# A change to a kernel

A Trainium2 kernel in raw Bass. Each change is traced through the code before it is run; then its result is given, and at the end why.

## The inputs

From the reference program:

~~~python
D_MODEL = 1024
BATCH = 1
SEQ = 512
DEPTH = 2
GRID_W = 64
CTX_LEN = 256
N_MIXERS = 4
GROUP_WIDTH = D_MODEL // N_MIXERS
MIX_WIDTH = N_MIXERS * GROUP_WIDTH
HEAD_DIM = 64
D_FF = 4 * D_MODEL
EPS = 1e-6
NEG_INF = -1e30
ROPE_BASE = 10000.0
DA_HEADS = GROUP_WIDTH // HEAD_DIM
DA_QK_DIM = HEAD_DIM // 2
DA_V_DIM = HEAD_DIM
DA_Q_BLOCK = 128
HG_HEADS = 4
HG_DK = GROUP_WIDTH // HG_HEADS
HG_DV = GROUP_WIDTH // HG_HEADS
HG_CHUNK = 64
NA_HEADS = GROUP_WIDTH // HEAD_DIM
NA_KH = 8
NA_KW = 16
NA_Q_BLOCK_W = 16
NA_BAND_W = 2 * NA_KW
SW_HEADS = GROUP_WIDTH // HEAD_DIM
SW_KV_HEADS = 2
SW_GROUPS = SW_HEADS // SW_KV_HEADS
SW_WINDOW = 128
SW_BLOCK = 128
IN_SIZES = (GROUP_WIDTH, GROUP_WIDTH, GROUP_WIDTH,
            GROUP_WIDTH, GROUP_WIDTH, GROUP_WIDTH, GROUP_WIDTH, GROUP_WIDTH,
            GROUP_WIDTH, GROUP_WIDTH, GROUP_WIDTH,
            SW_HEADS * HEAD_DIM, SW_KV_HEADS * HEAD_DIM, SW_KV_HEADS * HEAD_DIM)
IN_COLS = sum(IN_SIZES)
def setup_inputs(seed: int = 0) -> dict:
    key = jax.random.key(seed)
    ks = jax.random.split(key, 24)
    def nrm(k, shape, s):
        return s * jax.random.normal(k, shape, jnp.float32)
    def gain(k, shape):
        return 1.0 + 0.02 * jax.random.normal(k, shape, jnp.float32)
    L = DEPTH
    return {
        'x': nrm(ks[0], (BATCH, SEQ, D_MODEL), 1.0),
        'c': nrm(ks[1], (BATCH, D_MODEL), 1.0),
        'ctx': nrm(ks[2], (BATCH, CTX_LEN, D_MODEL), 1.0),
        'c_ctx': nrm(ks[3], (D_MODEL,), 1.0),
        'w_mod': nrm(ks[4], (L, D_MODEL, 6 * D_MODEL), 0.5 * D_MODEL ** -0.5),
        'b_mod': nrm(ks[5], (L, 6 * D_MODEL), 0.01),
        'norm1_g': gain(ks[6], (L, D_MODEL)),
        'norm2_g': gain(ks[7], (L, D_MODEL)),
        'w_in': nrm(ks[8], (L, D_MODEL, IN_COLS), D_MODEL ** -0.5),
        'w_out': nrm(ks[9], (L, MIX_WIDTH, D_MODEL), MIX_WIDTH ** -0.5),
        'da_q_gain': gain(ks[10], (L, DA_QK_DIM)),
        'da_k_gain': gain(ks[11], (L, DA_QK_DIM)),
        'da_lambda': nrm(ks[12], (L, 4, DA_QK_DIM), 0.1),
        'da_sub_gain': gain(ks[13], (L, DA_V_DIM)),
        'hg_lb_logits': nrm(ks[14], (L, 2, GROUP_WIDTH), 0.5),
        'hg_out_gain': gain(ks[15], (L, HG_DV)),
        'na_q_gain': gain(ks[16], (L, HEAD_DIM)),
        'na_k_gain': gain(ks[17], (L, HEAD_DIM)),
        'na_rpb': nrm(ks[18], (L, NA_HEADS, 2 * NA_KH - 1, 2 * NA_KW - 1), 0.1),
        'sw_q_gain': gain(ks[19], (L, HEAD_DIM)),
        'sw_k_gain': gain(ks[20], (L, HEAD_DIM)),
        'sw_sink': nrm(ks[21], (L, SW_HEADS), 1.0),
        'w_ff1': nrm(ks[22], (L, D_MODEL, D_FF), D_MODEL ** -0.5),
        'w_ff2': nrm(ks[23], (L, D_FF, D_MODEL), D_FF ** -0.5),
    }
def setup_inputs(seed=0):
    import zlib
    import numpy as np
    out = dict(_drawn_inputs(seed))
    spreads = {}
    factors = {'norm1_g': 8.0,
     'norm2_g': 4.432,
     'da_q_gain': 8.0,
     'da_k_gain': 8.0,
     'da_lambda': 3.409,
     'da_sub_gain': 64.0,
     'hg_out_gain': 8.0,
     'na_q_gain': 8.0,
     'na_k_gain': 8.0,
     'na_rpb': 23.101,
     'sw_q_gain': 8.0,
     'sw_k_gain': 8.0,
     'sw_sink': 8.0}
    for name, (base, spread) in spreads.items():
        noise = np.random.default_rng([zlib.crc32(name.encode()), seed]).standard_normal(out[name].shape)
        drawn = base * np.exp(spread * noise) if base else spread * noise
        out[name] = jnp.asarray(drawn.astype(out[name].dtype))
    for name, factor in factors.items():
        out[name] = (out[name] * factor).astype(out[name].dtype)
    return out
~~~

## The kernel

This version passes the check below. Parts that the changes do not touch are left out, as marked.

~~~python
import math
from contextlib import ExitStack
import numpy as np
import concourse.bass as bass
from concourse import mybir
F32 = mybir.dt.float32
F32R = mybir.dt.float32r
U8 = mybir.dt.uint8
ALU = mybir.AluOpType
ACT = mybir.ActivationFunctionType
AX = mybir.AxisListType
P = 128
# ... lines 13 to 16 left out
DEPTH = 2
# ... lines 18 to 46 left out
def shape_constants():
# ... lines 48 to 56 left out
    for hd, cp, cc, cs in ((32, C_P32, C_CA, C_SA), (64, C_P64, C_CS, C_SS)):
# ... lines 58 to 63 left out
        f[:, cs:cs + LAT] = np.sin(ang)
# ... lines 65 to 90 left out
SEG_MAJOR = (("out", 0, 3), ("ff2", 0, 3, 3), ("ff1", 0, 0, 0), ("prj", 0, "NAq"),
             ("out", 1, 3), ("ff1", 1, 0, 0), ("prj", 1, "NAk"))
MOD_COL = (0, 1, 0, 0)
norm_segs = lambda l, which: (2, 3) if which == 2 and l == DEPTH - 1 else (1, 0)
def chunks_of(u):
    l = u[1]
    lat_only = l == DEPTH - 1
    if u[0] == "mod":
        return ["row", "turn"]
    if u in SEG_MAJOR:
        return [(ct, s) for s in norm_segs(u[1], 1 if u[0] in ("prj", "ff2") else 2) for ct in range(2)]
    if u[0] == "outB":
        return [(k, s) for k in range(2 * OUT_SPLIT) for s in range(1 if lat_only else 2)]
    if u[0] in ("outA", "out", "ff1", "ff2"):
        return [(ct, s) for ct in range(2) for s in range(1 if lat_only else 2)]
    if u[2] in ("DAv", "HGi"):
        return [("tok", tt) for tt in range(6)]
    if lat_only and u[2] in ("NAq", "SWq", "DAq", "HGg", "HGq"):
        return [(ct, 0) for ct in range(2)]
    return [(ct, s) for ct in range(2) for s in range(2)]
def fill_plan():
# ... lines 112 to 114 left out
    for l in range(DEPTH):
        tiles = 6 if l < DEPTH - 1 else 4
        for m, names, n in (("NA", ("SWq", "SWkv"), 2 * tiles), ("SW", ("DAq", "DAk", "DAv"), 2 * tiles),
                            ("DA", ("HGq", "HGi"), 4 * tiles), ("HG", (), 6 * tiles)):
            chunks = [(("prj", l, name), c) for name in names for c in chunks_of(("prj", l, name))]
# ... lines 120 to 166 left out
def dense_order():
    both, one = (0, 1), (1,)
    groups = []
    def whole(u):
        groups.extend((u, c, both) for c in chunks_of(u))
    for l in range(DEPTH):
# ... lines 173 to 189 left out
        for q in range(4):
            for kind in ("ff1", "ff2"):
# ... lines 192 to 196 left out
def build(nc, t):
# ... lines 198 to 211 left out
    def unit_dmas(u):
# ... lines 213 to 231 left out
        if kind == "ff1":
# ... lines 233 to 251 left out
    with ctx:
# ... lines 253 to 380 left out
        for which in (1, 2):
# ... lines 382 to 407 left out
        N = lambda u, c: group_no[u, c]
        k_tiles = lambda u: OUT_A if u[0] in ("outA", "outB") else KT
        out_chunks = lambda l: [(("outA", l, j), c) for j in range(OUT_SPLIT) for c in chunks_of(("outA", l, j))]
        def wait_used(eng, u):
            eng.wait_ge(group_done, N(u, "row" if u[0] == "mod" else chunks_of(u)[-1]) + 1)
        def wait_read(eng, u, n=None):
            if n is None:
                for n in sorted(N(u, c) for c in chunks_of(u)[-2:]):
# ... lines 416 to 493 left out
        ROPE = {"SW": (C_P64, C_CS, C_SS), "DA": (C_P32, C_CA, C_SA)}
# ... lines 495 to 536 left out
        def ff_index(l, q, j, c):
            s = 1 if l == DEPTH - 1 else 2
            extra = 2 if l == DEPTH - 1 and q + j else 0
            return (q * 4 + j) * 2 * s + extra + chunks_of(("ff1", l, q, j)).index(c)
        for m, l in UNITS:
            last_prj = {"NA": ("prj", l, "NAv"), "SW": ("prj", l, "NAv"), "DA": ("prj", l, "NAv")}[m]
            dense_before[m, l] = sum(group_bank[n] == 0 for n in range(N(last_prj, chunks_of(last_prj)[-1]) + 1))
# ... lines 544 to 691 left out
        def _(pe):
# ... lines 693 to 698 left out
            def warm(n, times):
                if group_turn[n]:
                    pe.wait_ge(bank_free[group_bank[n]], group_turn[n])
                for _ in range(times):
                    pe.matmul(bank(n), ident, cf[:, 0:512], start=True, stop=True)
            def dense(u, *cs, ready=None, part=range(KT)):
                s = split_no[u] % 2
                first = cs[0] == chunks_of(u)[0]
                for c in cs:
                    if part[0] == 0:
                        start_group(N(u, c))
                hi, lo = (hhi, hlo) if u[0] == "ff2" else (xhi, mix_lo if u[0] == "out" else xlo)
                for i in part:
# ... lines 712 to 716 left out
                    for c in cs:
                        if c[0] == "tok":
                            a, b = P * c[1], P * c[1] + P
                            out = bank(N(u, c))[:, 0:UC]
                            trips = ((hi[:, k, a:b], whi[:, s, k, :]), (hi[:, k, a:b], wlo[:, s, k, :]), (lo[:, k, a:b], whi[:, s, k, :]))
                        else:
                            ct, (a, b) = c[0], SEGS[c[1]]
                            out = bank(N(u, c))[:, 0:b - a]
# ... lines 725 to 729 left out
                        if i == KT - 1:
                            mm.then_inc(group_done, 1)
            def dense_out(u, c, ready=None, part=None):
                s = split_no[u]
                a_side = u[0] == "outA"
                first = c == chunks_of(u)[0]
                steps = range(OUT_A) if a_side else range(2)
                n = N(u, c)
                for i in part or steps:
                    if i == 0:
                        start_group(n)
                    k = MIX_ORDER[i if a_side else OUT_A + i]
                    if ready:
                        ready(i)
                    if first:
                        pe.wait_ge(lo_done, LO_PARTS * s + (i // 2 + 1 if a_side else 2 * i + 2))
                    a, b = SEGS[c[1]]
                    kw, w0 = (i, P * c[0]) if a_side else (OUT_SPLIT * i + c[0] // 2, P * (c[0] % 2))
                    wh, wl = whi[:, s % 2, kw, w0:w0 + P], wlo[:, s % 2, kw, w0:w0 + P]
                    high, low = mix_high(k)[:, a:b], mix_lo[:, k, a:b]
                    out = bank(n)[:, 0:b - a]
                    pe.matmul(out, wh, high, start=(i == 0), stop=False)
                    pe.matmul(out, wh, low, start=False, stop=False)
                    mm = pe.matmul(out, wl, high, start=False, stop=(i == steps[-1]))
                    if i == steps[-1]:
                        mm.then_inc(group_done, 1)
            def dense_unit(u, ready, between=None):
                cs = chunks_of(u)
                if u in SEG_MAJOR:
                    dense(u, *cs[:2], ready=ready, part=range(KT // 2))
                    if between:
                        between()
                    dense(u, *cs[:2], ready=ready, part=range(KT // 2, KT))
                    if u == ("prj", 0, "NAq"):
                        warm(N(u, cs[2]), 5)
                    elif u[0] == "prj":
                        warm(N(u, cs[2]), 3)
                    dense(u, *cs[2:], ready=lambda k: ready(KT + k))
                    return
                dense(u, *cs[:2], ready=ready)
                for c in cs[2:]:
                    dense(u, c)
            def modulation(u, c):
                n = N(u, c)
                start_group(n)
                if c == "row":
                    if index[u] == 0:
                        pe.wait_ge(*upto(0, "silu_done", 1))
                    pe.wait_ge(landed[index[u] % 2], landed_at[u])
                    for k in range(KT):
                        q = 32 * (k % 4)
                        mm = pe.matmul(bank(n)[q:q + 32, 0:UC], silu_c[:, k, :], raw[:, index[u] % 2, k, :],
                                       start=(k < 4), stop=(k >= KT - 4))
                else:
                    wait_read(pe, None, N(u, "row"))
                    for i in range(2):
                        mm = pe.matmul(bank(n)[:, 2 * i:2 * i + 2], mrow[:, P * i:P * i + P], cf[:, C_SEL:C_SEL + 2],
                                       start=True, stop=True)
                mm.then_inc(group_done, 1)
            def fill(slot):
                for u, c, a, b in slot:
                    if u[0] == "mod":
                        modulation(u, c)
                    else:
                        dense(u, c, part=range(a, b))
            def average(l, which, n, buffer, start, stop):
                a, b = SEGS[norm_segs(l, which)[n]]
                mm = pe.matmul(sp_[:, n, 0:b - a], cf[:, C_ONE:C_ONE + P], nsq[:, buffer, a:b], start=start, stop=stop)
                if stop:
                    mm.then_inc(ls(l, f"ms{which}"), 1)
                return mm
            def first_sums():
                first = N(("prj", 0, "NAq"), chunks_of(("prj", 0, "NAq"))[0])
                warm(first, 3)
                pe.wait_ge(*upto(0, "acc1", KT - 1))
                pe.wait_ge(*upto(0, "xt_copied", 2 * KT))
                for n in range(2):
                    average(0, 1, n, 0, True, True)
                warm(first, 5)
            def closing_unit(u, l, which):
# ... lines 810 to 817 stand in the diff
                mm.then_inc(ls(l, f"sq{which}_read"), 1)
                pe.wait_ge(*upto(l, f"sq{which}", KT - 1))
                average(l, which, 0, 1, False, False)
                pe.wait_ge(*upto(l, f"sq{which}", KT))
# ... lines 822 to 827 stand in the diff
                pe.wait_ge(*upto(l, f"sq{which}", KT + 2))
                average(l, which, 1, 0, False, True)
            def head_norms(m, l):
                tiles = tiles_of(m, l)
                last_tile = len(tiles) - 1
                def project(i):
                    n, ct, _ = tiles[i]
                    if i == 0:
                        dense_unit(("prj", l, n), lambda k: pe.wait_ge(*upto(l, "xn1", k + 1)),
                                   (lambda: last_sums(l, 1)) if l else None)
                    elif i >= 2:
                        for s, _ in enumerate(tile_segs(l, n)):
                            if m == "NA":
                                pe.wait_ge(*upto(l, "xn1", 2 * KT))
                            dense(("prj", l, n), (ct, s))
                def sums(i):
                    if m != "NA" and i == last_tile:
                        pe.wait_ge(*upto(l, m + "_sqd", 1))
                    else:
                        pe.wait_ge(*upto(l, m + "_sq", i + 1))
                    at, n, blocks = head_cols(m, l, i)
                    for b in range(blocks):
                        mm = pe.matmul(sp_[:, 0, at + n * b:at + n * b + n], squared(m, i)[:, P * b:P * b + P],
                                       cf[:, AVG[m]:AVG[m] + P:WIDE[m]], start=True, stop=True)
                    mm.then_inc(ls(l, m + "_ms"), 1)
                def spread(i):
                    pe.wait_ge(*upto(l, m + "_wide", i + 1))
                    if i >= 2:
                        pe.wait_ge(*upto(l, m + "_scaled", i - 1))
                    end = tile_len(l, tiles[i][0])
                    for b in range(end // P):
                        mm = pe.transpose(spread_out(i, end)[:, P * b:P * b + P], buf(m, "y")[:, i % 2, P * b:P * b + P], ident)
                    mm.then_inc(ls(l, m + "_rstd"), 1)
                def turn(i):
                    k = 1 if tiles[i][0][2] == "k" else 0
                    if i == 0:
                        pe.wait_ge(*upto(l, m + "_pgd", 1))
                    if i >= 2:
                        pe.wait_ge(*upto(l, m + "_rotread", i - 1))
                    pe.matmul((tp, op_)[i % 2][:, :], buf(m + "n", "pg")[:, k, :], buf(m, "xr")[:, tiles[i][2], 0:LAT],
                              start=True, stop=True).then_inc(ls(l, m + "_rot"), 1)
                def values(i):
                    if i == 1:
                        pe.wait_ge(*upto(l, "SW_vfree", 1))
                    for b in ((0, 1, 2, 3), (4, 5))[i]:
                        mm = pe.transpose(gp[:, 0, P * (b - 4 * i):P * (b - 4 * i) + P], buf("SW", "vt")[:, 0, P * b:P * b + P], ident)
                    mm.then_inc(ls(l, "SW_vturn"), 1)
                if m == "NA":
                    u = ("prj", l, "NAv")
                    for i in range(4):
                        project(i)
                        if i >= 1:
                            sums(i - 1)
                    sums(3)
                    dense(u, (0, 0))
                    spread(0)
                    spread(1)
                    dense(u, (0, 1))
                    spread(2)
                    spread(3)
                    dense(u, (1, 0))
                    dense(u, (1, 1))
                    wait_read(pe, u)
                    for i in range(9):
                        o = 8 * (0, 16, 32, 48, 8, 24, 40)[i] if i < 7 else LAT + P * (i - 7)
                        if i >= 2:
                            pe.wait_ge(*upto(l, "NA_vfree", i - 1))
                        for ct in range(2):
                            mm = pe.transpose((tp, op_)[i % 2][:, P * ct:P * ct + P], buf("NA", "vt")[:, ct, o:o + P], ident)
                        mm.then_inc(ls(l, "NA_vturn"), 1)
                    return
                wait_read(pe, ("prj", l, {"SW": "SWkv", "DA": "DAv"}[m]))
                if m == "SW":
                    pe.wait_ge(bank_free[0], dense_before[m, l])
                    values(0)
                turn(0)
                turn(1)
                sums(0)
                sums(1)
                if m == "DA":
# ... lines 908 to 917 left out
            def attention(m, l):
# ... lines 919 to 993 left out
                if m == "DA":
                    u = ("prj", l, "HGf0")
                    out_norm("DA", l, buf("DA", "y"), [lambda i=i: dense(u, chunks_of(u)[i]) for i in range(2)])
# ... lines 997 to 1014 left out
            def hgrn(l):
# ... lines 1016 to 1019 left out
                for name in ("HGf0", "HGf1", "HGg"):
                    u = ("prj", l, name)
                    for c in chunks_of(u)[2 if name == "HGf0" else 0:]:
# ... lines 1023 to 1051 left out
                slot0 = next((N(u, c) for slot in FILL["HG", l] for u, c, _, _ in slot))
                pe.wait_ge(*gupto("cumdone", 4))
                differences(0)
                warm(slot0, 2)
# ... lines 1056 to 1114 left out
                warm(N(*chunks[2 if last else 3]), 5 if last else 2)
# ... lines 1116 to 1173 left out
            for l in range(DEPTH):
# ... lines 1175 to 1180 left out
                for c in chunks_of(u):
                    dense_out(u, c, ready=lambda i: pe.wait_ge(*upto(l, "mixsplit", OUT_A + i + 1)))
                closing_unit(("out", l, OUT_SPLIT), l, 2)
                for q in range(4):
                    for j in range(4):
                        u = ("ff1", l, q, j)
                        if j == q == 0:
                            dense_unit(u, lambda k: pe.wait_ge(*upto(l, "xn2", k + 1)), lambda: last_sums(l, 2))
                        else:
                            for c in chunks_of(u):
                                dense(u, c)
                    for j in range(4):
# ... lines 1193 to 1197 left out
                        else:
                            for c in chunks_of(u):
# ... lines 1200 to 1210 left out
        def _(act):
# ... lines 1212 to 1217 left out
            last_group = lambda u: N(u, "row" if u[0] == "mod" else chunks_of(u)[-1])
# ... lines 1219 to 1234 left out
            def fill(slot):
                for u, c in slot:
                    if c == ("row" if u[0] == "mod" else chunks_of(u)[-1]):
                        after_unit(u)
            def empty(slot):
                for u, c in slot:
                    if c == "turn":
                        continue
                    n = N(u, c)
# ... lines 1244 to 1257 left out
            def norm(l, which, between=None):
                sh = 0 if which == 1 else 3
                for i in range(2 * KT):
# ... lines 1261 to 1264 left out
                    if i == KT + 1 and which == 2:
                        for c in chunks_of(("ff1", l, 0, 0))[:2]:
                            relu(l, 0, 0, c)
                    if i == KT + 1 and which == 1:
                        u = ("prj", l, "NAq" if l < DEPTH - 1 else "NAk")
                        for ct, s1 in chunks_of(u)[:2]:
                            n = N(u, (ct, s1))
# ... lines 1272 to 1279 left out
            def relu(l, q, j, c):
                n = N(("ff1", l, q, j), c)
# ... lines 1282 to 1300 left out
            def squares(l, which, j, u):
                segs = len(chunks_of(u)) // 2
                end = SEGS[segs - 1][1]
                for k in (2 * j, 2 * j + 1):
                    for s in range(segs):
                        wait_read(act, None, N(u, (k % 2, s)))
# ... lines 1307 to 1309 left out
            def closing_squares(l, which, u, n):
                for ct, s in chunks_of(u)[2 * n:2 * n + 2]:
                    a, b = SEGS[s]
                    wait_read(act, None, N(u, (ct, s)))
# ... lines 1314 to 1319 left out
            def head_norms(m, l):
# ... lines 1321 to 1360 left out
                if m == "NA":
                    n = N(("prj", l, tiles[0][0]), (1, 0))
# ... lines 1363 to 1463 left out
            def hgrn(l):
# ... lines 1465 to 1471 left out
                for half in range(2):
                    u = ("prj", l, f"HGf{half}")
                    for c in chunks_of(u):
                        n = N(u, c)
# ... lines 1476 to 1487 left out
                for c in chunks_of(u):
                    n = N(u, c)
# ... lines 1490 to 1620 left out
            for l in range(DEPTH):
# ... lines 1622 to 1640 left out
                for k in range(2 * OUT_SPLIT):
                    for n in [N(("outB", l), (k, s)) for s in range(1 if last else 2)]:
# ... lines 1643 to 1650 left out
                for q in range(4):
                    for j in range(4):
                        u = ("ff1", l, q, j)
                        for c in chunks_of(u):
# ... lines 1655 to 1678 left out
        def _(dve):
# ... lines 1680 to 1685 left out
            def fill(slot):
                for u, c in slot:
                    n = N(u, c)
# ... lines 1689 to 1742 left out
            def grid_copy(l, n, ct, s, slot):
                g = N(("prj", l, n), (ct, s))
# ... lines 1745 to 1774 left out
            def add_and_norm(kind, gate_chunk, l, norm_layer, which):
# ... lines 1776 to 1786 left out
                cs = chunks_of(u)
                add_back(u, gate_chunk, l, cs=cs[:2])
                norm(norm_layer, which, closing=lambda: add_back(u, gate_chunk, l, cs=cs[2:]))
            def out_and_norm(l):
                segs = 1 if l == DEPTH - 1 else 2
                for k in range(2 * OUT_SPLIT):
                    add_back(("outB", l), 2, l, cs=[(k, s) for s in range(segs)])
# ... lines 1794 to 1797 left out
                cs = chunks_of(u)
                add_back(u, 2, l, cs=cs[:2])
                norm(l, 2, closing=lambda: add_back(u, 2, l, cs=cs[2:]))
            def head_norms(m, l):
                tiles = tiles_of(m, l)
                xr = buf(m, "xr")
                def copy(i):
# ... lines 1805 to 1808 left out
                    for s, _ in enumerate(tile_segs(l, n)):
                        wait_read(dve, None, N(("prj", l, n), (ct, s)))
# ... lines 1811 to 1833 left out
                def rope(i):
                    slot = tiles[i][2]
                    cs = ROPE[m][2]
                    rot = buf(m, "rot")[:, i % 2, :]
                    dve.wait_ge(*upto(l, m + "_rot", i + 1))
                    V.tensor_tensor(rot, (tp, op_)[i % 2][:, :], cf[:, cs:cs + LAT], ALU.mult).then_inc(ls(l, m + "_rotread"), 1)
# ... lines 1840 to 1848 left out
                def values(c):
                    ct, s = c
                    a, b = SEGS[s]
                    g = N(("prj", l, "NAv"), c)
# ... lines 1853 to 2001 left out
            def hgrn(l):
# ... lines 2003 to 2009 left out
                def gates(h):
# ... lines 2011 to 2016 left out
                    for s in range(2):
                        wait_read(dve, None, N(("prj", l, f"HGf{h // 2}"), (h % 2, s)))
# ... lines 2019 to 2034 left out
                def open_gate(i):
                    c = chunks_of(u)[i]
                    n = N(u, c)
# ... lines 2038 to 2050 left out
                for i in range(0 if last else 1, len(chunks_of(u))):
# ... lines 2052 to 2102 left out
                def add(n):
                    u, c = chunks[n]
                    add_back(u, 2, l, cs=[c])
# ... lines 2106 to 2197 left out
            def add_back(u, gate_chunk, l, cs=None):
                for c in cs or chunks_of(u):
                    n = N(u, c)
# ... lines 2201 to 2243 left out
            for l in range(DEPTH):
# ... lines 2245 to 2260 left out
                for q in range(4):
                    for j in range(4):
                        u = ("ff1", l, q, j)
                        for c in chunks_of(u):
# ... lines 2265 to 2267 left out
                            wait_read(dve, None, N(u, c))
# ... lines 2269 to 2304 left out
~~~

## The check

Each version is built for the chip and then run in the instruction-level simulator with its race detector on. The run must end, and the outputs must be finite and agree with the reference within bounds. A version can fail by a data race, a semaphore race, a deadlock, NaN or inf, wrong values, a read of memory that it has not written, or a refusal by the build. The simulator fills memory that was never written with NaN and refuses most reads of bytes that still belong to an earlier tile.

## Change 1, to the kernel above

~~~diff
--- before.py
+++ after.py
@@ -810,8 +810,6 @@
                 cs = chunks_of(u)
                 dense(u, cs[0])
                 dense(u, cs[1])
-                if l == DEPTH - 1 and which == 2:
-                    warm(N(u, cs[2]), 5)
                 pe.wait_ge(*upto(l, f"acc{which}", KT - 3))
                 for n in range(2):
                     mm = average(l, which, n, 0, True, False)
@@ -822,6 +820,9 @@
                 average(l, which, 0, 0, False, True)
                 dense(u, cs[2])
                 dense(u, cs[3])
+                if l == DEPTH - 1 and which == 2:
+                    follow = ("ff1", l, 0, 0)
+                    warm(N(follow, chunks_of(follow)[0]), 4)
                 pe.wait_ge(*upto(l, f"sq{which}", KT + 1))
                 average(l, which, 1, 1, False, False)
             def last_sums(l, which):
~~~

### Trace

1. The diff has two hunks, both in `closing_unit` on the PE queue.
   - Hunk 1 removes `warm(N(u, cs[2]), 5)`, which ran only for l = 1, which = 2. That takes away five matmuls into the bank of `cs[2]` and the `bank_free` wait in front of them.
   - Hunk 2 adds `follow = ("ff1", l, 0, 0)` and `warm(N(follow, chunks_of(follow)[0]), 4)` after `dense(u, cs[3])` and before the `sq2` KT+1 wait. It touches the bank of the first ff1 group, `bank_free`, and reads `ident` and `cf`.

2. New names. With l = 1, `follow` is `("ff1", 1, 0, 0)`, which stands in `SEG_MAJOR`. `chunks_of` takes that branch with `norm_segs(1, 2)` = (2, 3) and gives (0,2), (1,2), (0,3), (1,3). The first is (0,2). `dense_unit` later calls `dense(u, *cs[:2], ...)` with the same chunk, and `dense` calls `start_group(N(u, c))`, so the key exists in `group_no`. For l = 0 the condition is false.

3. What goes with the removed block. Its wait was `pe.wait_ge(bank_free[group_bank[n]], group_turn[n])` for `cs[2]`. Does a later write of that bank lose its order? `dense(u, cs[2])` starts at part 0, so `start_group(N(u, cs[2]))` runs before its first matmul. The body of `start_group` is left out, but every dense group without a warm before it depends on it.

4. Did that wait also cover the averages into `sp_`? The averages keep `pe.wait_ge(*upto(l, "acc2", KT - 3))` and then the `sq2` waits KT-1 and KT. The earlier mixer's use of `sp_` lies behind the `mixsplit` waits in `dense_out`, which PE passes before `closing_unit`. The removed wait named only `cs[2]`'s bank, hence evacuation of an earlier dense group; whatever else it ordered, the averages keep the waits above.

5. Bank contents at the new warm. It writes 512 fp32 columns, one 2 KiB bank, with `start=True`. Could it overwrite `cs[2]` or `cs[3]` before DVE reads them? `warm` waits for `bank_free` to reach the turn of the ff1 group. A turn counts the earlier groups in that bank, as `pe.wait_ge(bank_free[0], dense_before[m, l])` with `dense_before` a count of bank-0 groups shows. If the previous tenant is `cs[2]` or `cs[3]`, PE stops until it has been evacuated, so there is neither a lost sum nor an engine collision.

6. Can that wait deadlock? The new point lies ahead of `average(l, 2, 1, 1, False, False)` and of the closing wait on `sq2` KT+1.
   - Tenant `cs[2]`: DVE evacuates it in `closing=lambda: add_back(u, 2, l, cs=cs[2:])`. It needs `group_done` of `cs[2]`, whose matmuls are already issued. Whatever `norm` wants from segment 0 comes from `average(l, which, 0, 0, False, True)`, which stops and increments `ms2` ahead of the dense pair.
   - Tenant `cs[3]`: the same, with its matmuls also issued in front.
   The average that is now behind the warm has stop=False, so `average` increments nothing for it and no engine can be waiting on it.

7. Is there a circle through ACT? `closing_squares` does `wait_read(act, None, N(u, (ct, s)))`, so `sq2` KT+1 comes after evacuation rather than the reverse. ACT's `relu(l, 0, 0, c)` at i == KT+1 needs ff1 groups. In the old order PE already called `start_group` for both ff1 chunks before `last_sums` ran as `between`, so evacuation of both tenants had to be possible before the final segment-1 average. The new wait asks for no more than that, only sooner, and only the closing wait on `sq2` KT+1 and the non-signalling average separate the two points.

8. Data left by the warm. After four matmuls the bank holds junk with its written bits set. The ff1 group restarts it: `start_group`, then `dense` from k = 0, whose start flag is in left-out lines 725 to 729. The same pattern, `warm(N(u, cs[2]), 5)` followed by `dense(u, *cs[2:])`, stands in `dense_unit`. The warm raises no `group_done`, so no reader picks the junk up.

9. Open accumulation in `sp_[:, 1]`. The average with start=True came before and more follow with start=False. Does the warm's start clear its bits? The Trainium skill's PSUM page limits the clear to the 2 KiB bank written, on the quadrants written. `bank(n)` is a dense bank, distinct from `sp_`, and dense groups with start=True already run between those same averages.

10. Operands: `ident` and `cf[:, 0:512]` are constants used by earlier warms; 512 columns fit one bank. No allocation changes.

11. Weighing. The riskiest new access is the early write into ff1's first bank. It is closed by `pe.wait_ge(bank_free[group_bank[n]], group_turn[n])`, whose increment depends only on groups already issued. What stays unseen is DVE's `norm` body and the bank assignment. The forecast is a pass.

Verdict before the run: it passes the check (chance of passing: 90 in 100).

### Result

The version passed the check. It also gave the right result on a Trainium2 chip.

## Why change 1 passed

A near version deadlocked:

~~~text
DeadlockException: Deadlock detected!
simulate(): machine quiescent with 44 timeline(s) still parked — deadlock:
  core 0 I-1140: parked on SemWait { wait: SyncWait { sync_type: semaphore, id: 107, ant_name: Some("hi_done"), wait_mode: sem_ge_imm, wait_value: Some(53), wait_reg: None }, receive_overhead_ns: 35 }
  core 0 I-16983: parked on SemWait { wait: SyncWait { sync_type: semaphore, id: 143, ant_name: Some("ms1"), wait_mode: sem_ge_imm, wait_value: Some(4), wait_reg: None }, receive_overhead_ns: 8 }
[cut]
~~~

From that version to this one:

~~~diff
--- before.py
+++ after.py
@@ -821,5 +821,5 @@
                 dense(u, cs[2])
                 dense(u, cs[3])
-                if l == DEPTH - 1:
+                if l == DEPTH - 1 and which == 2:
                     follow = ("ff1", l, 0, 0)
                     warm(N(follow, chunks_of(follow)[0]), 4)
~~~

The riskiest place is the wait inside the new `warm`: `pe.wait_ge(bank_free[group_bank[n]], group_turn[n])`. A turn can be reached only when every earlier group of that bank has been issued and evacuated. That rule is inferred from `warm` and from the bank-0 count in `dense_before`; the lines that build `group_turn` are left out.

With `if l == DEPTH - 1 and which == 2`, the follower is the first group of `("ff1", l, 0, 0)`. PE issues it directly after `closing_unit(("out", l, OUT_SPLIT), l, 2)`, and `cs[2]` and `cs[3]` have already been issued. The segment-0 average has already raised `ms2`. So evacuation can go on without PE.

The near version lacked `and which == 2`. Its `warm` therefore also ran in the l = 1, which = 1 call, likely the closing unit of layer 0's last ff2. There the ff1 group of layer 1 still has all of that layer's `prj` and out groups ahead of it. PE must issue those itself, so it waits forever.

The message fits. `ms1` is parked at 4, likely the segment-1 sum of layer 1, which `last_sums(l, 1)` would finish after the stuck `warm`. The part of the message shown does not include PE's own `bank_free` wait, and `hi_done` 53 is likely a consequence.

The trace in hindsight. The forecast was right. Step 6 decided it, with step 5: the awaited tenants have "matmuls also issued in front", and step 11 states the general form, "depends only on groups already issued". 

Step 6 names only `cs[2]` and `cs[3]`; it does not say that ff1's first group comes next, which the calls after `closing_unit` show. It also leaves unasked what the same `warm` would do at which = 1.

Steps 3, 5, 8 and 9 rested on left-out lines: `start_group`, the construction of `group_turn`, ff1's start flag and the bank map. The pass settles those doubts for the simulator, and the correct chip run agrees.

To carry over. When a filler matmul that waits for a later group's bank turn is moved earlier, check, for every call its condition admits, that all groups ahead of that turn are already issued and can be evacuated without the waiting engine.
